# A change to a kernel

A Trainium2 kernel in Tile. Each change is traced through the code before it is run; then its result is given, and at the end why.

## The inputs

From the reference program:

~~~python
D_MODEL = 1024
BATCH = 1
SEQ = 256
DEPTH = 2
CONV_CH = D_MODEL // 4
CONV_WIDTH = 31
MOBA_HEADS = 4
MOBA_HEAD_DIM = D_MODEL // 16
MOBA_WIDTH = MOBA_HEADS * MOBA_HEAD_DIM
MOBA_BLOCK = 256
MOBA_TOPK = 3
MOBA_Q_CHUNK = 64
GLA_HEADS = 4
GLA_WIDTH = D_MODEL // 2
GLA_DV = GLA_WIDTH // GLA_HEADS
GLA_DK = GLA_DV // 2
GLA_GATE_RANK = 16
GLA_TAU = 16.0
GLA_CHUNK = 32
MIX_WIDTH = CONV_CH + MOBA_WIDTH + GLA_WIDTH
D_FF = 2816
FFN_CONV_WIDTH = 3
NORM_EPS = 1e-6
NEG_INF = -1e30
COL_A = 2 * CONV_CH
COL_B = 3 * MOBA_WIDTH
COL_C_Q = GLA_HEADS * GLA_DK
COL_C_K = GLA_HEADS * GLA_DK
COL_C_V = GLA_WIDTH
COL_C_G = GLA_GATE_RANK
COL_C_R = GLA_WIDTH
COL_C = COL_C_Q + COL_C_K + COL_C_V + COL_C_G + COL_C_R
IN_COLS = COL_A + COL_B + COL_C
CTX_LEN = 256
GRID_W = 64
HEAD_DIM = 64
N_HEADS = D_MODEL // HEAD_DIM
NA_HEADS = N_HEADS // 2
WA_HEADS = N_HEADS - NA_HEADS
WA_KV_HEADS = max(1, WA_HEADS // 4)
NA_KH = 8
NA_KW = 16
WA_WINDOW = 128
WA_BLOCK = 128
N_MOD = 9
def setup_inputs(seed=0):
    out = dict(first_inputs(seed))
    for name, value in second_inputs(seed + 1).items():
        if name != "x":
            out[name + "_2"] = value
    return out
def setup_inputs(seed=0):
    import zlib
    import numpy as np
    out = dict(_drawn_inputs(seed))
    spreads = {}
    factors = {'conv_b': 2.856,
     'conv_ln_b': 5.712,
     'ffn_conv_b': 2.914,
     'b_ada_2': 2.778,
     'norm_g_2': 8.0,
     'qk_norm_g_2': 8.0,
     'na_rpb_2': 8.0,
     'wa_sink_2': 8.0}
    for name, (base, spread) in spreads.items():
        noise = np.random.default_rng([zlib.crc32(name.encode()), seed]).standard_normal(out[name].shape)
        drawn = base * np.exp(spread * noise) if base else spread * noise
        out[name] = __import__('jax').numpy.asarray(drawn.astype(out[name].dtype))
    for name, factor in factors.items():
        out[name] = (out[name] * factor).astype(out[name].dtype)
    return out
~~~

## The kernel

This version passes the check below. Parts that the changes do not touch are left out, as marked.

~~~python
import math
from contextlib import ExitStack
import numpy as np
import concourse.bass as bass
import concourse.tile as tile
from concourse import mybir
from concourse._compat import with_exitstack
F32 = mybir.dt.float32
F32R = mybir.dt.float32r
BF16 = mybir.dt.bfloat16
I32 = mybir.dt.int32
AF = mybir.ActivationFunctionType
OP = mybir.AluOpType
AX = mybir.AxisListType
PSUM = bass.MemoryType.PSUM
DEPTH = 2
D = 1024
KT = 8
T1 = 256
T2 = 512
DFF = 2816
NFT = DFF // 128
MASKED = -(2.0 ** 100)
EPS = 1e-6
LN_EPS = 1e-5
def _offsets(sizes):
    cols, off = {}, 0
    for n, k in sizes:
        cols[n] = (off, k)
        off += k
    return cols, off
# ... lines 32 to 35 left out
NG1 = PV1["cw0"][0]
PV2, NPV2 = _offsets([(f"{n}{l}", k) for l in range(DEPTH) for n, k in (("ng", 24), ("qkg", 4))] +
                     [(f"{n}{l}", k) for l in range(DEPTH) for n, k in (("bada", 72), ("sink", 8))] + [("cc", 16)])
NG2 = PV2["bada0"][0]
CA, NCA = _offsets([("o256", 128), ("o128", 128), ("bt", 128), ("suf", 128), ("cmask", 4)])
C32, NC32 = _offsets([("o1024", 128), ("ident", 128), ("blk64", 128), ("perm", 128), ("cos", 256), ("sin", 256)])
CB, NCB = _offsets([("ident", 128), ("causal", 128), ("wa0", 256), ("wa1", 256)])
class Stream:
    def __init__(self, nc, raw, split, items, rb, hb):
        self.nc, self.raw, self.split, self.items = nc, raw, split, items
        self.rb, self.hb = rb, hb
        self.di = self.si = self.gi = self.ndone = 0
        self.raws, self.parts, self.lows = {}, {}, []
    def late(self):
        while self.lows:
            lo, r, h, n = self.lows.pop(0)
            self.nc.vector.tensor_tensor(lo[:, :n], r[:, :n], h[:, :n], op=OP.subtract)
    def fetch(self):
        while self.di < len(self.items) and self.di < self.si + self.rb - len(self.lows):
            src, n = self.items[self.di]
            r = self.raw.tile([128, 1024], F32, name="wraw", tag="wraw", bufs=self.rb)
            self.nc.sync.dma_start(r[:, :n], src)
            self.raws[self.di] = r
            self.di += 1
    def pump(self):
        nc = self.nc
        self.late()
        room = self.si + 2
        while True:
            self.fetch()
            if self.si in self.raws and self.si < min(room, self.ndone + self.hb):
                n = self.items[self.si][1]
                r = self.raws.pop(self.si)
                h = self.split.tile([128, 1024], F32R, name="wh", tag="wh", bufs=self.hb)
                lo = self.split.tile([128, 1024], F32R, name="wl", tag="wl", bufs=self.hb)
                nc.scalar.activation(h[:, :n], r[:, :n], AF.Copy)
                self.lows.append((lo, r, h, n))
                self.parts[self.si] = (h, lo, n)
                self.si += 1
                if len(self.lows) == self.rb:
                    self.late()
                continue
            break
    def get(self, width):
        while self.gi >= self.si:
            self.pump()
        if self.gi >= self.si - len(self.lows):
            self.late()
        h, lo, n = self.parts.pop(self.gi)
        self.gi += 1
        return (h[:, :n].rearrange("p (k f) -> p k f", f=width), lo[:, :n].rearrange("p (k f) -> p k f", f=width))
    def done(self, n=1):
        self.ndone += n
        self.pump()
@with_exitstack
def body(ctx: ExitStack, tc: tile.TileContext, A, out, stop=None):
    nc = tc.nc
    V, S, PE, G = nc.vector, nc.scalar, nc.tensor, nc.gpsimd
    ctx.enter_context(tc.manual_schedule())
    cp = ctx.enter_context(tc.tile_pool(name="cp", bufs=1))
    wk = ctx.enter_context(tc.tile_pool(name="wk", bufs=2))
    raw = ctx.enter_context(tc.tile_pool(name="raw", bufs=1))
    spl = ctx.enter_context(tc.tile_pool(name="spl", bufs=1))
    pools = {}
    def mm_bank():
        return pools["ps"].tile([128, 512], F32, name="mm", tag="mm", bufs=4)
    def ax_bank():
        return pools["ps"].tile([128, 512], F32, name="ax", tag="ax", bufs=pools["nax"])
    items = []
    def whole(ap, n=1024):
        for i in range(ap.shape[0]):
            items.append((ap[i], n))
    def down_items(ap, cuts):
        for d in range(8):
            k0 = 0
            for n in cuts:
                items.append((ap[d, :, k0 * 128:(k0 + n) * 128], n * 128))
                k0 += n
    for l in range(DEPTH):
        whole(A["w1in"][l])
# ... lines 116 to 118 left out
    for l in range(DEPTH):
        for j in range(2):
            if j == 1:
                whole(A["w2k"][l])
                for half in range(2):
                    k0 = 0
                    for n in (3, 3, 2):
                        items.append((A["w2v"][l, half, :, k0 * 320:(k0 + n) * 320], n * 320))
                        k0 += n
                whole(A["w2q"][l])
                whole(A["w2out"][l])
            for half in range(2):
                whole(A["w2up"][l, j, half])
                down_items(A["w2dn"][l, j, half], (6, 5))
    RB, HB = 3, 6
    ADA_M, ADA_F, TAPS = 2, 1, 3
    st = Stream(nc, raw, spl, items, rb=RB, hb=HB)
    S.preload_act_table_set("natural_log_exp_and_others")
    xres = cp.tile([128, KT, T2], F32, name="xres")
    for k in range(0, KT, 2):
        nc.sync.dma_start(xres[:, k:k + 2, T1:], A["xT"][:, k:k + 2, :])
    c32 = cp.tile([128, NC32], F32, name="c32")
    pv2 = cp.tile([128, NPV2], F32, name="pv2")
    cb = cp.tile([128, NCB], BF16, name="cbf")
    epst = cp.tile([128, 2], F32, name="epst")
    V.memset(epst[:, 0:1], EPS)
    V.memset(epst[:, 1:2], LN_EPS)
    def P(name, i=0, n=1):
        if name in PV2:
            return pv2[:, PV2[name][0] + i:PV2[name][0] + i + n]
        return pv1[:, PV1[name][0] + i:PV1[name][0] + i + n]
    def K(name):
        t, (o, k) = (c32, C32[name]) if name in C32 else (ca, CA[name])
        return t[:, o:o + k]
    def KB(name):
        o, k = CB[name]
        return cb[:, o:o + k]
    cs = cp.tile([128, KT, 2], F32, name="cs")
    arow = cp.tile([72, 2, 128], F32, name="arow")
    mods = [cp.tile([128, 2, 72], F32, name=f"mods{l}") for l in range(DEPTH)]
    gains = [cp.tile([128, 2, 3, 8], F32, name=f"gains{l}") for l in range(DEPTH)]
    gates = [cp.tile([128, 2, 3, 8], F32, name=f"gates{l}") for l in range(DEPTH)]
    NAG = 18
    class Ada:
        def __init__(self):
            self.u = 0
            self.loaded = 0
            self.n = DEPTH * NAG * KT
            self.tiles = {}
            self.bank = None
        def load(self):
            while self.loaded < self.n and self.loaded < self.u + 3:
                l, r = divmod(self.loaded, NAG * KT)
                g, k = divmod(r, KT)
                t = p1.tile([128, 512], F32, name="araw", tag="araw", bufs=3)
                nc.sync.dma_start(t, A["w2ada"][l, g, k])
                self.tiles[self.loaded] = t
                self.loaded += 1
        def fill(self, n):
            for _ in range(n):
                if self.u >= self.n:
                    return
                l, r = divmod(self.u, NAG * KT)
                g, k = divmod(r, KT)
                t = self.tiles.pop(self.u)
                if self.bank is None:
                    self.bank = pools["ps"].tile([128, 128], F32, name="adab", tag="adab", bufs=1)
                    V.memset(self.bank, 0.0)
                for j in range(4):
                    PE.matmul(self.bank[32 * j:32 * j + 2, :], cs[:, k, :], t[:, 128 * j:128 * j + 128],
                              start=(k == 0), stop=(k == KT - 1))
                if k == KT - 1:
                    row = wk.tile([128, 128], F32, name="adarow", tag="adarow", bufs=2)
                    S.activation(row, self.bank, AF.Copy)
                    for c in range(2):
                        G.dma_start(arow[4 * g:4 * g + 4, c, :], row[c:c + 97:32, :])
                    if g == NAG - 1:
                        self.finish(l)
                self.u += 1
                self.load()
        def finish(self, l):
            pt = ax_bank()
            for c in range(2):
                PE.transpose(pt[:, 72 * c:72 * c + 72], arow[:, c, :], K("ident")[:72, :72])
            m = mods[l]
            for c in range(2):
                V.tensor_tensor(m[:, c, :], pt[:, 72 * c:72 * c + 72], P(f"bada{l}", 0, 72), op=OP.add)
                for j in range(3):
                    V.scalar_tensor_tensor(gains[l][:, c, j, :], m[:, c, (3 * j + 1) * 8:(3 * j + 2) * 8], 1.0,
                                           P(f"ng{l}", 8 * j, 8), op0=OP.add, op1=OP.mult)
                    V.tensor_scalar(gates[l][:, c, j, :], m[:, c, (3 * j + 2) * 8:(3 * j + 3) * 8],
                                    0.5 if j != 1 else 1.0, None, op0=OP.mult)
        def upto(self, l):
            self.fill((l + 1) * NAG * KT - self.u)
    ada = Ada()
    tables = ["natural_log_exp_and_others"]
    def lnexp():
        if tables[0] is None:
            tables[0] = "natural_log_exp_and_others"
            S.preload_act_table_set(tables[0])
    def other():
        tables[0] = None
    def mm3(o, wh, wl, xh, xl, start, stop):
        PE.matmul(o, wh, xh, start=start, stop=False)
        PE.matmul(o, wh, xl, start=False, stop=False)
        PE.matmul(o, wl, xh, start=False, stop=stop)
    def rs_act(v, t, eps=0):
        w = pools["wk"].tile([128, pools["w"]], F32, name="w", tag="rw", bufs=2)
        lnexp()
        S.activation(w[:, :t], v, AF.Ln, bias=epst[:, eps:eps + 1])
        r = pools["wk"].tile([128, pools["w"]], F32, name="r", tag="r0", bufs=2)
        S.activation(r[:, :t], w[:, :t], AF.Exp, scale=-0.5)
        S.activation(w[:, :t], r[:, :t], AF.Square)
        return w, r
    def rs_dve(v, t, w, r, eps=0):
        V.scalar_tensor_tensor(w[:, :t], v, EPS if eps == 0 else LN_EPS, w[:, :t], op0=OP.add, op1=OP.mult)
        V.scalar_tensor_tensor(r[:, :t], w[:, :t], -3.0, r[:, :t], op0=OP.add, op1=OP.mult)
        return r
    def rs(v, t, eps=0):
        return rs_dve(v, t, *rs_act(v, t, eps), eps)
    def sumsq(acc, src, first):
        if first:
            S.activation(acc, src, AF.Square)
        else:
            q = sq_tile()
            S.activation(q[:, :256], src, AF.Square)
            V.tensor_tensor(acc, acc, q[:, :256], op=OP.add)
    def mean_rs(acc):
        v = ax_bank()
        PE.matmul(v[:, :256], K("o1024"), acc, start=True, stop=True)
        return rs(v[:, :256], 256)
    def sq_tile():
        return pools["wk"].tile([128, pools["w"]], F32, name="sq", tag="sq", bufs=3)
    def split2(h, lo, src):
        S.activation(h, src, AF.Copy)
        V.tensor_tensor(lo, src, h, op=OP.subtract)
    def new_acc(i=0):
        return wk.tile([128, 256], F32, name="acc", tag=f"acc{i}", bufs=1)
    def gemm_f(n, xh, xl, lo, hi):
        banks = []
        for i in range(0, n, 2):
            ch = [st.get(128) for _ in range(min(2, n - i))]
            bk = [mm_bank() for _ in ch]
            for k in range(KT):
                for b, (wh, wl) in zip(bk, ch):
                    mm3(b[:, :hi - lo], wh[:, k, :], wl[:, k, :], xh[:, k, lo:hi], xl[:, k, lo:hi],
                        k == 0, k == KT - 1)
            banks += bk
        return banks
    with ExitStack() as c1:
        p1 = c1.enter_context(tc.tile_pool(name="p1", bufs=1))
        pools["ps"] = c1.enter_context(tc.tile_pool(name="ps1", bufs=1, space=PSUM))
# ... lines 271 to 273 left out
        pv1 = p1.tile([128, NPV1], F32, name="pv1")
        ca = p1.tile([128, NCA], F32, name="ca")
        gmask = p1.tile([128, 128], I32, name="gmask")
# ... lines 277 to 292 left out
        def normed(gname, first=False):
            r = mean_rs(acc)
            xh = p1.tile([128, KT, T1], F32R, name="xh", tag="xh")
            xl = p1.tile([128, KT, T1], F32R, name="xl", tag="xl")
            ys = {}
            for k in range(KT + 1):
                if k < KT:
                    ys[k] = p1.tile([128, T1], F32, name="y", tag="y", bufs=3)
# ... lines 301 to 308 left out
        def add_res(d, bank):
            nonlocal acc
            V.tensor_tensor(xin[:, d, :], bank[:, :T1], xin[:, d, :], op=OP.add)
            if d == 0:
                acc = new_acc()
                S.activation(acc, xin[:, d, :], AF.Square)
                return
            q = sq_tile()
            S.activation(q[:, :T1], xin[:, d, :], AF.Square)
            behind.append(q)
            while len(behind) > (1 if d < 7 else 0):
                V.tensor_tensor(acc, acc, behind.pop(0)[:, :T1], op=OP.add)
        def mixer(mp, l):
            xh, xl = normed(f"gmix{l}", l == 0)
            gw = mp.tile([17, 256], F32, name="gw")
            nc.sync.dma_start(gw, A["gate"][l])
            pg = mp.tile([32, T1], F32, name="pg")
            G.memset(pg, 1.0)
            at = mp.tile([128, 4, 2, 128], F32, name="at")
            G.memset(at, 0.0)
            hc = mp.tile([128, 2, 30 + T1], F32, name="hc")
            G.memset(hc[:, :, 0:30], 0.0)
            S.preload_act_table_set("sigmoid_and_others")
            def glu(ct):
                bv, bg = gemm_f(2, xh, xl, 0, T1)
                sg = p1.tile([128, T1], F32, name="sg", tag="y", bufs=3)
                other()
                S.activation(sg, bg[:, :T1], AF.Sigmoid)
                V.tensor_tensor(hc[:, ct, 30:30 + T1], bv[:, :T1], sg, op=OP.mult)
                st.done(2)
# ... lines 339 to 348 left out
            acv = mp.tile([128, 2, T1], F32, name="acv")
            taps = [(j, ct) for j in range(31) for ct in range(2)]
            def conv(n):
                for _ in range(min(n, len(taps))):
                    j, ct = taps.pop(0)
                    w = P(f"cw{l}", 31 * ct + j)
                    if j == 0:
                        V.tensor_scalar(acv[:, ct, :], hc[:, ct, 0:T1], w, P(f"cb{l}", ct), op0=OP.mult, op1=OP.add)
                    else:
                        V.scalar_tensor_tensor(acv[:, ct, :], hc[:, ct, j:j + T1], w, acv[:, ct, :],
                                               op0=OP.mult, op1=OP.add)
            def ftile(ev, n=TAPS):
                bank = gemm_f(1, xh, xl, 0, T1)[0]
                ev(bank)
                st.done()
                ada.fill(ADA_M)
                conv(n)
            def vtiles(n, parts, width, dst, hooks):
                banks = [mm_bank() for _ in range(2)]
                k = 0
# ... lines 369 to 385 left out
            def pair(tag):
                return mp.tile([128, 512], F32, name=tag, tag=tag)
            def two(t):
                return t.rearrange("p (a b) -> p a b", a=2)
# ... lines 390 to 427 left out
            def within(par):
                a_ps[par] = ax_bank()
                r0, r1 = 64 * par, 64 * par + 64
                for dt in range(2):
                    for tt in range(2):
                        o = dt * 256 + tt * 128
                        PE.matmul(a_ps[par][:, o:o + 128], two(kg)[r0:r1, dt, tt * 128:tt * 128 + 128],
                                  two(qg)[r0:r1, dt, tt * 128:tt * 128 + 128], start=True, stop=True)
            def masked(par):
                m = bass.AP(tensor=gmask.tensor, offset=gmask.offset, ap=[list(gmask.ap[0]), [0, 2], [1, 128]])
                for dt in range(2):
                    V.copy_predicated(at[:, 2 * dt + par], m,
                                      a_ps[par][:, dt * 256:dt * 256 + 256].rearrange("p (t i) -> p t i", t=2))
            kdm = {}
            def parts(tt):
                kdm[tt] = mp.tile([128, 4, 256], F32, name="kdm", tag="kdm")
                for cc in range(4 if tt == 0 else 3):
                    S.activation(kdm[tt][:, cc, :], two(kd)[:, tt, :], AF.Copy, scale=K("cmask")[:, cc:cc + 1])
            pst, mnm = {}, {}
            def m_scores(h):
                j, r0, r1 = h // 2, 64 * (h % 2), 64 * (h % 2) + 64
                q, k = two(mq), two(mk)
                s_ps = ax_bank()
                PE.matmul(s_ps[:, 0:128], q[r0:r1, j, 0:128], k[r0:r1, j, 0:128], start=True, stop=False)
                PE.matmul(s_ps[:, 0:128], KB("ident"), KB("causal"), start=False, stop=True)
                PE.matmul(s_ps[:, 128:384], q[r0:r1, j, 128:256], k[r0:r1, j, :], start=True, stop=False,
                          skip_group_check=True)
                PE.matmul(s_ps[:, 256:384], KB("ident"), KB("causal"), start=False, stop=True, skip_group_check=True)
                pst[h] = s_ps
            MQ = ((0, 128), (128, 384))
            def m_soft(h):
                s_ps = pst[h]
                nm = wk.tile([128, 2], F32, name="nm", tag="nm", bufs=4)
                sm = wk.tile([128, 2], F32, name="sm", tag="sm", bufs=4)
                p = mp.tile([128, 384], F32, name="p", tag="mp", bufs=2)
                for q, (a, b) in enumerate(MQ):
                    V.tensor_reduce(nm[:, q:q + 1], s_ps[:, a:b], axis=AX.X, op=OP.max, negate=True)
                lnexp()
                for q, (a, b) in enumerate(MQ):
                    S.activation(p[:, a:b], s_ps[:, a:b], AF.Exp, bias=nm[:, q:q + 1], accum_out=sm[:, q:q + 1])
                pst[h] = (p, sm)
            def m_scale(h):
                p, sm = pst[h]
                V.reciprocal(sm, sm)
                for q, (a, b) in enumerate(MQ):
                    V.tensor_scalar(p[:, a:b], p[:, a:b], sm[:, q:q + 1], None, op0=OP.mult)
            def m_trans(h):
                p, _ = pst[h]
                t_ps = ax_bank()
                for i in range(3):
                    PE.transpose(t_ps[:, i * 128:i * 128 + 128], p[:, i * 128:i * 128 + 128], K("ident"))
                pst[h] = mp.tile([128, 384], F32, name="pt", tag="mpt", bufs=2)
                S.activation(pst[h], t_ps[:, 0:384], AF.Copy)
            mo = {}
            def m_av(j):
# ... lines 483 to 491 left out
                om = p1.tile([128, T1], F32, name="om", tag="u", bufs=4)
# ... lines 493 to 496 left out
            yh = mp.tile([128, KT, T1], F32R, name="yh")
            yl = mp.tile([128, KT, T1], F32R, name="yl")
            def m_mean(j):
                om, q = mo[j]
                v = ax_bank()
                PE.matmul(v[:, :T1], K("blk64"), q[:, :T1], start=True, stop=True)
                mo[j] = (om, v, rs_act(v[:, :T1], T1))
            def m_norm(j):
                om, v, (w, r) = mo[j]
                r = rs_dve(v[:, :T1], T1, w, r)
                y = p1.tile([128, T1], F32, name="y", tag="y", bufs=3)
                V.scalar_tensor_tensor(y, om, P(f"mobag{l}", j), r[:, :T1], op0=OP.mult, op1=OP.mult)
                split2(yh[:, 2 + j, :], yl[:, 2 + j, :], y)
# ... lines 510 to 514 left out
            vs = mp.tile([128, 2, 512], F32, name="vs")
            sta = mp.tile([128, 2, 8, 128], F32, name="sta")
            dps = {}
            def states(tt):
                for dt in range(2):
                    dps[dt] = ax_bank()
                    for cc in range(4 if tt == 0 else 3):
                        for par in range(2):
                            h = 2 * dt + par
                            PE.matmul(dps[dt][64 * par:64 * par + 64, cc * 128:cc * 128 + 128],
                                      kdm[tt][:, cc, h * 64:h * 64 + 64], vs[:, tt, h * 128:h * 128 + 128],
                                      start=True, stop=True, skip_group_check=True)
            def scan(tt):
                for cc in range(4 if tt == 0 else 3):
                    c = 4 * tt + cc
                    for dt in range(2):
                        d = dps[dt][:, cc * 128:cc * 128 + 128]
                        if c == 0:
                            V.tensor_copy(sta[:, dt, 1, :], d)
                        else:
                            V.scalar_tensor_tensor(sta[:, dt, c + 1, :], sta[:, dt, c, :],
                                                   two(eg)[:, dt, 32 * c + 31:32 * c + 32], d, op0=OP.mult, op1=OP.add)
# ... lines 537 to 564 left out
            def g_sq(par):
                s4 = wk.tile([128, 4], F32, name="s4", tag="s4", bufs=2)
# ... lines 567 to 571 left out
                w4 = wk.tile([128, 4], F32, name="w4", tag="w4", bufs=2)
                r4 = wk.tile([128, 4], F32, name="r4", tag="r4", bufs=2)
# ... lines 574 to 584 left out
            def g_trans(par):
                gps[par] = ax_bank()
                for i in range(4):
                    PE.transpose(gps[par][:, i * 128:i * 128 + 128], on[par][:, i * 128:i * 128 + 128], K("ident"))
            sr = mp.tile([128, 4, T1], F32, name="sr")
            def g_out(par):
                for dt in range(2):
                    h = 2 * dt + par
                    y = p1.tile([128, T1], F32, name="y", tag="y", bufs=3)
                    V.scalar_tensor_tensor(y, gps[par][:, dt * 256:dt * 256 + 256], P(f"glag{l}", h), sr[:, h, :],
                                           op0=OP.mult, op1=OP.mult)
                    split2(yh[:, 4 + h, :], yl[:, 4 + h, :], y)
            def rtile(j):
                ftile(lambda b: S.activation(sr[:, j, :], b[:, :T1], AF.Copy))
# ... lines 599 to 635 left out
            for ct in range(2):
                y = p1.tile([128, T1], F32, name="y", tag="y", bufs=3)
# ... lines 638 to 657 left out
        for l in range(DEPTH):
            with tc.tile_pool(name=f"mp{l}", bufs=1) as mp:
# ... lines 660 to 663 left out
            with ExitStack() as cf:
                fp = cf.enter_context(tc.tile_pool(name=f"fp{l}", bufs=1))
                xh, xl = normed(f"gffn{l}")
                hids = []
                def conv3(bank, t):
                    u = p1.tile([128, T1], F32, name="u", tag="u", bufs=4)
                    w = lambda j: P(f"fcw{l}", 3 * t + j)
                    S.activation(u, bank[:, :T1], AF.Identity, bias=P(f"fcb{l}", t), scale=w(2))
                    V.scalar_tensor_tensor(u[:, 1:], bank[:, 0:T1 - 1], w(1), u[:, 1:], op0=OP.mult, op1=OP.add)
                    V.scalar_tensor_tensor(u[:, 2:], bank[:, 0:T1 - 2], w(0), u[:, 2:], op0=OP.mult, op1=OP.add)
                    return u
                def pair_out(f, bg, bu):
                    ug = conv3(bg, 2 * f)
                    uu = conv3(bu, 2 * f + 1)
                    other()
                    S.activation(ug, ug, AF.Silu)
                    V.tensor_tensor(uu, ug, uu, op=OP.mult)
                    hh = fp.tile([128, T1], F32R, name="hh", tag=f"hh{f}")
                    hl = fp.tile([128, T1], F32R, name="hl", tag=f"hl{f}")
                    split2(hh, hl, uu)
                    hids.append((hh, hl))
                for f in range(2):
                    pair_out(f, *gemm_f(2, xh, xl, 0, T1))
                    st.done(2)
                for f in range(2, NFT):
                    b0 = gemm_f(1, xh, xl, 0, T1)[0]
                    st.done()
                    ada.fill(ADA_F)
                    b1 = gemm_f(1, xh, xl, 0, T1)[0]
                    pair_out(f, b0, b1)
                    st.done()
                    ada.fill(ADA_F)
                for d in range(8):
                    b = mm_bank()
                    k = 0
                    for _ in range(3):
# ... lines 700 to 703 left out
                        st.done()
                        ada.fill(ADA_F)
                    add_res(d, b)
            if stop == f"ffn{l}":
                nc.sync.dma_start(out, xin)
                return
        r = mean_rs(acc)
        ada.upto(DEPTH - 1)
        for k in range(KT):
            V.scalar_tensor_tensor(xres[:, k, T1:], xin[:, k, :], P("gfin", k), r[:, :T1], op0=OP.mult, op1=OP.mult)
        if stop == "block1":
            nc.sync.dma_start(out, xres[:, :, T1:])
            return
    p2 = ctx.enter_context(tc.tile_pool(name="p2", bufs=1))
    pools["ps"] = ctx.enter_context(tc.tile_pool(name="ps2", bufs=1, space=PSUM))
    pools["nax"] = 4
    pools["wk"], pools["w"] = p2, 512
    HALF = ((1, 0, T1), (0, T1, T2))
    accs = [None, None]
    waiting = []
    xh = p2.tile([128, KT, T2], F32R, name="xh2")
    xl = p2.tile([128, KT, T2], F32R, name="xl2")
    def sq_res(h, d):
        _, a, b = HALF[h]
        if d == 0:
            accs[h] = new_acc(h)
            S.activation(accs[h], xres[:, d, a:b], AF.Square)
            return
        q = sq_tile()[:, :256]
        S.activation(q, xres[:, d, a:b], AF.Square)
        waiting.append((h, q))
        while len(waiting) > (0 if d == 7 else 2):
            i, q = waiting.pop(0)
            V.tensor_tensor(accs[i], accs[i], q, op=OP.add)
    def add_res2(h, d, bank, l, j, lo):
        c, a, b = HALF[h]
        V.scalar_tensor_tensor(xres[:, d, a:b], bank[:, a - lo:b - lo], gates[l][:, c, j, d:d + 1], xres[:, d, a:b],
                               op0=OP.mult, op1=OP.add)
    def norm_half(h, l, j):
        c, a, b = HALF[h]
# ... lines 744 to 747 left out
        for k in range(KT + 1):
            if k < KT:
                y = ys[k] = p2.tile([128, 512], F32, name="y2", tag="t2", bufs=3)
                sh = mods[l][:, c, 24 * j + k:24 * j + k + 1]
                V.scalar_tensor_tensor(y[:, :256], xres[:, k, a:b], gains[l][:, c, j, k:k + 1], r[:, :256],
                                       op0=OP.mult, op1=OP.mult)
                S.activation(xh[:, k, a:b], y[:, :256], AF.Identity, bias=sh)
# ... lines 755 to 758 left out
    def first_group(n, lo, l, j):
# ... lines 760 to 774 left out
        return banks
    def down(d0, parts, rhs, l, j, lo, sq, hook):
        nk = sum(parts)
        hs = [h for h in range(2) if HALF[h][1] >= lo]
        end = sq is None
        split = sq and len(hs) == 2
        def fin(h, d, b):
            add_res2(h, d, b, l, j, lo)
            if sq:
                sq_res(h, d)
            if end:
                nc.sync.dma_start(out[:, d, :], xres[:, d, T1:])
        for d in range(d0, 6 if split else 8):
            b = mm_bank()
            k = 0
            for _ in parts:
                wh, wl = st.get(128)
                for kk in range(wh.shape[1]):
                    rh, rl = rhs(k, lo, T2)
                    mm3(b[:, :T2 - lo], wh[:, kk, :], wl[:, kk, :], rh, rl, k == 0, k == nk - 1)
                    k += 1
                if k < nk:
                    st.done()
            for h in hs:
                fin(h, d, b)
            st.done()
        if not split:
            hook()
            return
        ch = {d: [st.get(128) for _ in parts] for d in (6, 7)}
        banks = {d: mm_bank() for d in (6, 7)}
        for h in range(2):
            _, a, c = HALF[h]
            for d in (6, 7):
                k = 0
                for wh, wl in ch[d]:
                    for kk in range(wh.shape[1]):
                        if (h, d, k) == (1, 6, nk // 2):
                            hook()
                        rh, rl = rhs(k, a, c)
                        mm3(banks[d][:, a - lo:c - lo], wh[:, kk, :], wl[:, kk, :], rh, rl, k == 0, k == nk - 1)
                        k += 1
                fin(h, d, banks[d])
                if h == 1:
                    st.done(len(parts))
    NH = NFT // 2
    def ffn2(fp, l, j, lo, hook):
        t = T2 - lo
        end = (l, j) == (DEPTH - 1, 1)
        def pair_out(bg, bu):
            g = p2.tile([128, 512], F32, name="g2", tag="t2", bufs=3)
            other()
            S.activation(g[:, :t], bg[:, :t], AF.Silu)
            V.tensor_tensor(g[:, :t], g[:, :t], bu[:, :t], op=OP.mult)
            hh = fp.tile([128, 512], F32R, name="hh2", tag="hh2", bufs=NH + 1)
            hl = fp.tile([128, 512], F32R, name="hl2", tag="hl2", bufs=NH + 1)
            split2(hh[:, :t], hl[:, :t], g[:, :t])
            return hh, hl
        for half in range(2):
            hids = []
            f0 = 0
            if half == 0:
                banks = first_group(4, lo, l, 2 * j)
                for i in range(2):
                    hids.append(pair_out(banks[2 * i], banks[2 * i + 1]))
                    st.done(2)
                f0 = 2
            for _ in range(f0, NH):
                b0 = gemm_f(1, xh, xl, lo, T2)[0]
                st.done()
                b1 = gemm_f(1, xh, xl, lo, T2)[0]
                hids.append(pair_out(b0, b1))
                st.done()
            if half == 1 and not end:
                lnexp()
            down(0, (6, 5), lambda k, a, b: (hids[k][0][:, a - lo:b - lo], hids[k][1][:, a - lo:b - lo]), l, 2 * j, lo,
                 False if half == 0 else None if end else True, hook if half == 1 else (lambda: None))
    def attention(ap, l, hook):
        last = l == DEPTH - 1
        qlo = T1 if last else 0
        t = T2 - qlo
        qkg = ap.tile([128, 2], F32, name="qkg")
        for i in range(2):
            V.tensor_scalar(qkg[:, i:i + 1], P(f"qkg{l}", 2 * i), 0.125, None, op0=OP.mult)
        kT = ap.tile([128, 5, T2], F32, name="kT")
        va = ap.tile([128, 4, 640], F32, name="va")
        def qk_norm(bank, t, gain, dst, rope):
# ... lines 862 to 865 left out
            def mean():
                state["v"] = ax_bank()
                PE.matmul(state["v"][:, :t], K("blk64"), q[:, :t], start=True, stop=True)
                state["rs"] = rs_act(state["v"][:, :t], t)
            def mul():
                r = rs_dve(state["v"][:, :t], t, *state["rs"])
                V.tensor_tensor(dst, dst, r[:, :t], op=OP.mult)
            xd = dst[:, t - 256:t]
            def turn():
                state["p"] = ax_bank()
                PE.matmul(state["p"][:, :256], K("perm"), xd, start=True, stop=True)
                V.tensor_tensor(xd, xd, K("cos"), op=OP.mult)
            def add():
                a = p2.tile([128, 512], F32, name="rp", tag="t2", bufs=3)
                V.tensor_tensor(a[:, :256], state["p"][:, :256], K("sin"), op=OP.mult)
                V.tensor_tensor(xd, xd, a[:, :256], op=OP.add)
            return [mean, mul] + ([turn, add] if rope else [])
        banks = first_group(4, 0, l, 1)
        for i in range(4):
# ... lines 885 to 894 left out
        def k_start(i):
            kn[i] = qk_norm(kT[:, i, :], T2, P(f"qkg{l}", 1 if i < 4 else 3), kT[:, i, :], i == 4)
        for i in range(5):
            todo += [lambda i=i: k_start(i)] + [lambda i=i, s=s: kn[i][s]() for s in range(2 if i < 4 else 4)]
        def side(n):
            for _ in range(min(n, len(todo))):
                todo.pop(0)()
        for half in range(2):
# ... lines 903 to 921 left out
        def load_bias(j, hh):
            if j < 4:
                tb = ap.tile([128, 2, 256], F32, name="rpb", tag="rpb", bufs=3)
                G.dma_start(tb, A["rpb"][l, 2 * j + hh])
                rpb[j, hh] = tb
# ... lines 927 to 946 left out
        def soft(u):
            na = u.j < 4
            u.nm = wk.tile([128, 2], F32, name="nm", tag="nm", bufs=4)
            u.sm = wk.tile([128, 2], F32, name="sm", tag="sm", bufs=4)
            u.p = ap.tile([128, 512], F32, name="p2", tag="p2", bufs=3)
# ... lines 952 to 960 left out
            if not na:
                u.es = wk.tile([128, 2], F32, name="es", tag="es", bufs=4)
                S.activation(u.es[:, :n], u.nm[:, :n], AF.Exp, bias=sink)
        def scale(u):
            n = len(u.segs)
            if u.j >= 4:
                V.tensor_tensor(u.sm[:, :n], u.sm[:, :n], u.es[:, :n], op=OP.add)
            V.reciprocal(u.sm[:, :n], u.sm[:, :n])
            for i, (a, b) in enumerate(u.segs):
                V.tensor_scalar(u.p[:, a:b], u.p[:, a:b], u.sm[:, i:i + 1], None, op0=OP.mult)
        def trans(u):
# ... lines 972 to 974 left out
            if u.qt is None:
                pt = ap.tile([128, 2, 256], F32, name="ptc", tag="ptc", bufs=2)
# ... lines 977 to 979 left out
            else:
                if u.qt == 0:
                    pts[u.j, u.hh, "x"] = ap.tile([128, 4, 256], F32, name="ptx", tag="ptx", bufs=2)
# ... lines 983 to 988 left out
        def vcol(j, hh):
            return (2 * j + hh) * 64 if j < 4 else 512 + hh * 64
        ys = ap.tile([128, 6, T2], F32, name="yatt")
# ... lines 992 to 1006 left out
        def products():
            for j in range(8):
# ... lines 1009 to 1014 left out
                qT = ap.tile([128, 512], F32, name="qT", tag="qT", bufs=3)
# ... lines 1016 to 1038 left out
        def run(n):
            for _ in range(n):
                if next(gen, None) == "wait":
                    return
        for _ in range(8):
# ... lines 1044 to 1085 left out
        for _ in range(4):
            tick(None, 2)
        for _ in gen:
# ... lines 1089 to 1094 left out
    for l in range(DEPTH):
        last = l == DEPTH - 1
        qlo = T1 if last else 0
        with tc.tile_pool(name=f"f{l}0", bufs=1) as fp:
# ... lines 1099 to 1102 left out
        with tc.tile_pool(name=f"at{l}", bufs=1) as ap:
# ... lines 1104 to 1107 left out
        with tc.tile_pool(name=f"f{l}1", bufs=1) as fp:
# ... lines 1109 to 1112 left out
def _cols(v):
    return np.ascontiguousarray(v.reshape(-1, 128).T)
def _tiles(w, width=128):
    k, n = w.shape
    return np.ascontiguousarray(
        w.reshape(k // 128, 128, n // width, width).transpose(2, 1, 0, 3)).reshape(n // width, 128, -1)
# ... lines 1119 to 1148 left out
def na_index():
    q = (np.arange(128)[:, None] + 128 * np.arange(2)[None])[..., None]
    k = np.arange(256)
    row = k // 64 - q // 64 + 7
    qc, kc = q % 64, k % 64
    c0 = np.clip(qc - 8, 0, 48)
    return row, np.where((kc >= c0) & (kc < c0 + 16), kc - qc + 15, 31)
def pack(i):
# ... lines 1157 to 1163 left out
    for l in range(DEPTH):
# ... lines 1165 to 1170 left out
        c1[f"fcb{l}"] = _cols(g["ffn_conv_b"][l][fcols])
        c2[f"ng{l}"] = np.concatenate([_cols(g["norm_g_2"][l, j]) for j in range(3)], 1)
        c2[f"bada{l}"] = _cols(g["b_ada_2"][l])
        c2[f"qkg{l}"] = np.stack([np.tile(g["qk_norm_g_2"][l, j], 2) for j in range(4)], 1)
        c2[f"sink{l}"] = np.broadcast_to(g["wa_sink_2"][l][None], (128, 8))
    c1["gfin"] = _cols(g["final_g"])
    c2["cc"] = np.stack([_cols(g["c_2"][0]), _cols(g["c_ctx_2"])], 2).reshape(128, 16)
    a["pv1"], a["pv2"] = np.concatenate([c1[n] for n in PV1], 1), np.concatenate([c2[n] for n in PV2], 1)
    a["ca"], a["c32"], a["cbf"], a["gmask"] = constants()
    a["gate"] = np.stack([np.concatenate([g["gla_gate_w"][l], g["gla_gate_b"][l][None]], 0) for l in range(DEPTH)])
    a["rpb"] = np.pad(g["na_rpb_2"], ((0, 0), (0, 0), (0, 0), (0, 1)), constant_values=MASKED)[(...,) + na_index()]
    w1 = []
    for l in range(DEPTH):
        w = g["w_in"][l]
        gq, gk, gv, gg, gr = 1280, 1536, 1792, 2304, 2320
        ft = lambda c: _tiles(w[:, c:c + 128])
        o = [ft(0), ft(256), ft(128), ft(384)]
        o += [_tiles(np.concatenate([w[:, gg:gg + 16], w[:, gq:gq + 112]], 1))]
        o += [ft(gq), ft(gq + 128), ft(gk), ft(gk + 128), ft(512), ft(768)]
        o += [_tiles(w[:, 1024:1280], 256).reshape(128, 2, 1024).transpose(1, 0, 2)]
        o += [_tiles(w[:, gv:gv + 512], 512).reshape(128, 4, 1024).transpose(1, 0, 2)]
        o += [ft(640), ft(896), _tiles(w[:, gr:gr + 512])]
        w1.append(np.concatenate(o, 0))
    a["w1in"] = np.stack(w1)
    a["w1out"] = np.stack([_tiles(g["w_out"][l]) for l in range(DEPTH)])
    a["w1up"] = np.stack([_tiles(g["ffn_w_up"][l][:, fcols]) for l in range(DEPTH)])
    a["w1dn"] = np.stack([_tiles(g["ffn_w_down"][l]) for l in range(DEPTH)])
    h64 = np.arange(64)
    qcols = np.concatenate([np.arange(512)] + [512 + h * 64 + h64 for j in range(4) for h in (j, j + 4)])
    a["w2q"] = np.stack([_tiles(g["w_in_2"][l][:, qcols]) for l in range(DEPTH)])
    kcols = np.concatenate([np.arange(1024, 1536), np.arange(2048, 2176)])
    vcols = np.concatenate([np.arange(1536, 2048), np.arange(2176, 2304)])
    a["w2k"] = np.stack([_tiles(g["w_in_2"][l][:, kcols]) for l in range(DEPTH)])
    a["w2v"] = np.stack([_tiles(g["w_in_2"][l][:, vcols], 320) for l in range(DEPTH)])
    a["w2out"] = np.stack([_tiles(g["w_out_2"][l][qcols]) for l in range(DEPTH)])
    up, dn = [], []
    for l in range(DEPTH):
        for j in range(2):
            w = _tiles(g["w_ffn_up_2"][l, j][:, fcols])
            up.append(w.reshape(2, 22, 128, 1024))
            d = g["w_ffn_down_2"][l, j].reshape(2, DFF // 2, D)
            dn.append(np.stack([_tiles(d[h]) for h in range(2)]))
    a["w2up"] = np.stack(up).reshape(DEPTH, 2, 2, 22, 128, 1024)
    a["w2dn"] = np.stack(dn).reshape(DEPTH, 2, 2, 8, 128, 11 * 128)
    wa = g["w_ada_2"].reshape(DEPTH, 8, 128, 18, 512)
    a["w2ada"] = np.ascontiguousarray(wa.transpose(0, 3, 1, 2, 4))
    return a
_STOP = None
def kernel(**inputs):
    import concourse.bacc as _bacc
    from concourse.bass_utils import run_bass_kernel_spmd as _run
    nc = _bacc.Bacc("TRN2", target_bir_lowering=False, num_devices=1)
    arrays, aps = {}, {}
    for name, a in pack(inputs).items():
        a = np.ascontiguousarray(a)
        arrays[f"in_{name}"] = a
        aps[name] = nc.dram_tensor(f"in_{name}", a.shape, mybir.dt.from_np(a.dtype), kind="ExternalInput").ap()
    out = nc.dram_tensor("out_0", (128, KT, T1), F32, kind="ExternalOutput").ap()
    with tile.TileContext(nc) as tc:
        body(tc, aps, out, _STOP)
    r = _run(nc, [arrays], core_ids=[0])
    o = r.results[0]["out_0"]
    return np.ascontiguousarray(o.transpose(1, 0, 2).reshape(D, T1).T)[None]
~~~

## The check

Each version is built for the chip and then run in the instruction-level simulator with its race detector on. The run must end, and the outputs must be finite and agree with the reference within bounds. A version can fail by a data race, a semaphore race, a deadlock, NaN or inf, wrong values, a read of memory that it has not written, or a refusal by the build. The simulator fills memory that was never written with NaN and refuses most reads of bytes that still belong to an earlier tile. Tile gives a tile its slot at its first write; tiles of one tag take their slots in the order in which the code first writes them, while other ready work may be reordered; a deadlock over slots is found when the kernel is built.

## Change 1, to the kernel above

~~~diff
--- before.py
+++ after.py
@@ -52,7 +52,7 @@
             self.nc.vector.tensor_tensor(lo[:, :n], r[:, :n], h[:, :n], op=OP.subtract)
     def fetch(self):
         while self.di < len(self.items) and self.di < self.si + self.rb - len(self.lows):
-            src, n = self.items[self.di]
+            src, n, _ = self.items[self.di]
             r = self.raw.tile([128, 1024], F32, name="wraw", tag="wraw", bufs=self.rb)
             self.nc.sync.dma_start(r[:, :n], src)
             self.raws[self.di] = r
@@ -64,8 +64,13 @@
         while True:
             self.fetch()
             if self.si in self.raws and self.si < min(room, self.ndone + self.hb):
-                n = self.items[self.si][1]
+                _, n, use = self.items[self.si]
                 r = self.raws.pop(self.si)
+                if use is not None:
+                    use(r)
+                    self.parts[self.si] = None
+                    self.si += 1
+                    continue
                 h = self.split.tile([128, 1024], F32R, name="wh", tag="wh", bufs=self.hb)
                 lo = self.split.tile([128, 1024], F32R, name="wl", tag="wl", bufs=self.hb)
                 nc.scalar.activation(h[:, :n], r[:, :n], AF.Copy)
@@ -77,8 +82,14 @@
                 continue
             break
     def get(self, width):
-        while self.gi >= self.si:
-            self.pump()
+        while True:
+            while self.gi >= self.si:
+                self.pump()
+            if self.parts[self.gi] is not None:
+                break
+            self.parts.pop(self.gi)
+            self.gi += 1
+            self.ndone += 1
         if self.gi >= self.si - len(self.lows):
             self.late()
         h, lo, n = self.parts.pop(self.gi)
@@ -104,12 +115,12 @@
     items = []
     def whole(ap, n=1024):
         for i in range(ap.shape[0]):
-            items.append((ap[i], n))
+            items.append((ap[i], n, None))
     def down_items(ap, cuts):
         for d in range(8):
             k0 = 0
             for n in cuts:
-                items.append((ap[d, :, k0 * 128:(k0 + n) * 128], n * 128))
+                items.append((ap[d, :, k0 * 128:(k0 + n) * 128], n * 128, None))
                 k0 += n
     for l in range(DEPTH):
         whole(A["w1in"][l])
@@ -123,13 +134,18 @@
                 for half in range(2):
                     k0 = 0
                     for n in (3, 3, 2):
-                        items.append((A["w2v"][l, half, :, k0 * 320:(k0 + n) * 320], n * 320))
+                        items.append((A["w2v"][l, half, :, k0 * 320:(k0 + n) * 320], n * 320, None))
                         k0 += n
                 whole(A["w2q"][l])
                 whole(A["w2out"][l])
+            first = len(items)
             for half in range(2):
                 whole(A["w2up"][l, j, half])
                 down_items(A["w2dn"][l, j, half], (6, 5))
+            if l == 0:
+                for i in range(36):
+                    items.insert(first + 8 + i * 62 // 36 + i,
+                                 (A["w2ada"][36 * j + i], 1024, lambda r, i=36 * j + i: cond(i, r)))
     RB, HB = 3, 6
     ADA_M, ADA_F, TAPS = 2, 1, 3
     st = Stream(nc, raw, spl, items, rb=RB, hb=HB)
@@ -159,27 +175,36 @@
     gains = [cp.tile([128, 2, 3, 8], F32, name=f"gains{l}") for l in range(DEPTH)]
     gates = [cp.tile([128, 2, 3, 8], F32, name=f"gates{l}") for l in range(DEPTH)]
     NAG = 18
+    conds = {}
+    def cond_start(pool):
+        c = conds["c"] = pool.tile([128, 2, D], F32, name="cbc")
+        conds["junk"] = pool.tile([128, D], BF16, name="junk")
+        for i in range(2):
+            nc.sync.dma_start(c[:, i, :], A["crow"][i:i + 1, :].to_broadcast([128, D]))
+            S.activation(c[:, i, :], c[:, i, :], AF.Silu)
+    def cond(i, r):
+        for c in range(2):
+            V.scalar_tensor_tensor(conds["junk"], r, 1.0, conds["c"][:, c, :], op0=OP.mult, op1=OP.mult,
+                                   accum_out=mods[1][:, c, i:i + 1])
     class Ada:
         def __init__(self):
             self.u = 0
             self.loaded = 0
-            self.n = DEPTH * NAG * KT
+            self.n = NAG * KT
             self.tiles = {}
             self.bank = None
         def load(self):
             while self.loaded < self.n and self.loaded < self.u + 3:
-                l, r = divmod(self.loaded, NAG * KT)
-                g, k = divmod(r, KT)
+                g, k = divmod(self.loaded, KT)
                 t = p1.tile([128, 512], F32, name="araw", tag="araw", bufs=3)
-                nc.sync.dma_start(t, A["w2ada"][l, g, k])
+                nc.sync.dma_start(t, A["w1ada"][g, k])
                 self.tiles[self.loaded] = t
                 self.loaded += 1
         def fill(self, n):
             for _ in range(n):
                 if self.u >= self.n:
                     return
-                l, r = divmod(self.u, NAG * KT)
-                g, k = divmod(r, KT)
+                g, k = divmod(self.u, KT)
                 t = self.tiles.pop(self.u)
                 if self.bank is None:
                     self.bank = pools["ps"].tile([128, 128], F32, name="adab", tag="adab", bufs=1)
@@ -193,23 +218,23 @@
                     for c in range(2):
                         G.dma_start(arow[4 * g:4 * g + 4, c, :], row[c:c + 97:32, :])
                     if g == NAG - 1:
-                        self.finish(l)
+                        self.finish()
                 self.u += 1
                 self.load()
-        def finish(self, l):
+        def finish(self):
             pt = ax_bank()
             for c in range(2):
                 PE.transpose(pt[:, 72 * c:72 * c + 72], arow[:, c, :], K("ident")[:72, :72])
-            m = mods[l]
-            for c in range(2):
-                V.tensor_tensor(m[:, c, :], pt[:, 72 * c:72 * c + 72], P(f"bada{l}", 0, 72), op=OP.add)
-                for j in range(3):
-                    V.scalar_tensor_tensor(gains[l][:, c, j, :], m[:, c, (3 * j + 1) * 8:(3 * j + 2) * 8], 1.0,
-                                           P(f"ng{l}", 8 * j, 8), op0=OP.add, op1=OP.mult)
-                    V.tensor_scalar(gates[l][:, c, j, :], m[:, c, (3 * j + 2) * 8:(3 * j + 3) * 8],
-                                    0.5 if j != 1 else 1.0, None, op0=OP.mult)
-        def upto(self, l):
-            self.fill((l + 1) * NAG * KT - self.u)
+            ada_out(0, [pt[:, 72 * c:72 * c + 72] for c in range(2)])
+    def ada_out(l, src):
+        m = mods[l]
+        for c in range(2):
+            V.tensor_tensor(m[:, c, :], src[c], P(f"bada{l}", 0, 72), op=OP.add)
+            for j in range(3):
+                V.scalar_tensor_tensor(gains[l][:, c, j, :], m[:, c, (3 * j + 1) * 8:(3 * j + 2) * 8], 1.0,
+                                       P(f"ng{l}", 8 * j, 8), op0=OP.add, op1=OP.mult)
+                V.tensor_scalar(gates[l][:, c, j, :], m[:, c, (3 * j + 2) * 8:(3 * j + 3) * 8],
+                                0.5 if j != 1 else 1.0, None, op0=OP.mult)
     ada = Ada()
     tables = ["natural_log_exp_and_others"]
     def lnexp():
@@ -708,7 +733,7 @@
                 nc.sync.dma_start(out, xin)
                 return
         r = mean_rs(acc)
-        ada.upto(DEPTH - 1)
+        ada.fill(ada.n)
         for k in range(KT):
             V.scalar_tensor_tensor(xres[:, k, T1:], xin[:, k, :], P("gfin", k), r[:, :T1], op0=OP.mult, op1=OP.mult)
         if stop == "block1":
@@ -821,6 +846,9 @@
     def ffn2(fp, l, j, lo, hook):
         t = T2 - lo
         end = (l, j) == (DEPTH - 1, 1)
+        if l == 0:
+            other()
+            cond_start(fp)
         def pair_out(bg, bu):
             g = p2.tile([128, 512], F32, name="g2", tag="t2", bufs=3)
             other()
@@ -845,6 +873,8 @@
                 b1 = gemm_f(1, xh, xl, lo, T2)[0]
                 hids.append(pair_out(b0, b1))
                 st.done()
+            if half == 1 and (l, j) == (0, 1):
+                ada_out(1, [mods[1][:, c, :] for c in range(2)])
             if half == 1 and not end:
                 lnexp()
             down(0, (6, 5), lambda k, a, b: (hids[k][0][:, a - lo:b - lo], hids[k][1][:, a - lo:b - lo]), l, 2 * j, lo,
@@ -1212,8 +1242,10 @@
             dn.append(np.stack([_tiles(d[h]) for h in range(2)]))
     a["w2up"] = np.stack(up).reshape(DEPTH, 2, 2, 22, 128, 1024)
     a["w2dn"] = np.stack(dn).reshape(DEPTH, 2, 2, 8, 128, 11 * 128)
-    wa = g["w_ada_2"].reshape(DEPTH, 8, 128, 18, 512)
-    a["w2ada"] = np.ascontiguousarray(wa.transpose(0, 3, 1, 2, 4))
+    wa = g["w_ada_2"]
+    a["w1ada"] = np.ascontiguousarray(wa[0].reshape(8, 128, 18, 512).transpose(2, 0, 1, 3))
+    a["w2ada"] = np.ascontiguousarray(wa[1].T).reshape(72, 128, D)
+    a["crow"] = np.stack([g["c_2"][0], g["c_ctx_2"]])
     return a
 _STOP = None
 def kernel(**inputs):
~~~

### Trace

1. The diff, in order.
   - `fetch`: items become 3-tuples.
   - `pump`: an item with a `use` hands its raw tile (tag `wraw`, 3 slots) to `use(r)`, stores `parts[si] = None` and advances `si`, with no `wh`/`wl` tile.
   - `get`: skips `None` parts, adding 1 to `gi` and `ndone`.
   - `whole`, `down_items` and the `w2v` loop append `None`.
   - For `l == 0`, 36 extra items go into each of the two feed-forward ranges.
   - `cond_start` makes `cbc` [128,2,1024] F32 and `junk` [128,1024] BF16; `cond` writes one column of `mods[1]` by `accum_out`.
   - `Ada` shrinks to layer 0 and reads `w1ada`; `ada_out(l, src)` is split out of `finish`.
   - `ada.upto` becomes `ada.fill(ada.n)`.
   - `ffn2` calls `cond_start(fp)` for `l == 0`, and `ada_out(1, ...)` at `half == 1` of `(0, 1)`, before `down`.
   - `pack`: `w1ada`, a transposed `w2ada` (72,128,1024) and `crow`.

2. Tuples and raw slots. Every printed append carries three fields. `fetch` allows `di < si + 3 - len(lows)`. Live raw tiles are `di - si` fetched plus `len(lows)` held, so at most 3. A cond item in between: lows holds item 0, the cond at 1 is used, si = 2, so di may reach 4. Items 2 and 3 plus item 0 are live, which makes three, and the cond's slot is the free one. The pending subtraction of item 0 does not depend on item 3's load, so no cycle forms.

3. Can `get` return a `lo` whose subtraction has not been emitted? The test `self.gi >= self.si - len(self.lows)` assumes that lows are the last positions. With lows = [real at p] and a cond at p+1, si = p+2, and gi = p passes the test as "not late". That needs gi within 2 of si right after a pump. In the `ffn2` loops each `done` pumps at most 2 items, while there is at most one cond between two ordinary items (spacing 62/36 = 1.72). The lead therefore returns to about 6 on each `done`. After `first_group` and the two `done(2)` calls, si has room up to 10 against gi of 4 in local positions. In the split part of `down` four gets follow in a row, but those are ordinary items 72 to 75, and the last cond stands before 68. No printed trip brings gi that close.

4. Insert positions. One half has 22 up tiles and 8 × 2 = 16 down pieces, so 38; two halves give o0 to o75. Half 1's up tiles are o38 to o59 and its down pieces o60 to o75. Cond i lands at `first + 8 + i*62//36 + i`, which is just before ordinary item 8 + i*62//36, because i conds are already in front.
   - i = 0: before o8.
   - i = 18: 31, before o39.
   - i = 30: 1860//36 = 51, before o59.
   - i = 31: 1922//36 = 53, before o61.
   - i = 32: 55, before o63.
   - i = 33: 56, before o64.
   - i = 34: 58, before o66.
   - i = 35: 60, before o68.

   So five conds of each range lie inside half 1's down pieces.

5. Is `conds["c"]` set before the first cond? On entering `ffn2`, all earlier items are done and si is at most first + 6. Cond 0 is at first + 8, so it cannot be emitted before `cond_start`. For j = 0 the last cond precedes o68, and `get` must step over it before o68, inside the same `fp` pool. The lifetime of `cbc` holds.

6. Operands of `cond`. `r` and `cbc` are SBUF F32 [128,1024], both starting at partition 0. The output is BF16 in SBUF and the accumulator is an F32 [128,1] column. VectorE computes in fp32, as the Trainium skill's page on VectorE states, so the narrow `junk` is discarded data only. Row i of `w2ada` at partition p is column 128·i + p of `wa[1]`, and the sum over 1024 against silu(c) is the wanted dot product. `crow` is loaded by a row broadcast, and the in-place Silu runs after `other()`. Context order (0 = `c_2`, 1 = `c_ctx_2`) matches `cc`.

7. `ada_out(1, ...)` reads `mods[1][:, c, :]`, all 72 columns. Which of them have a writer by then? Columns 0 to 35 come from j = 0, all emitted. For j = 1 the call stands after the up loop of half 1 and before `down`. The last statement before it is `st.done()` for o59. Cond 30 was counted when `get` skipped it, so `ndone` equals the position of o60; call it N.
   `pump` emits only `si < min(room, self.ndone + self.hb)`, so positions N to N+5 at the very most:
   N = o60, N+1 = c31, N+2 = o61, N+3 = o62, N+4 = c32, N+5 = o63.
   c33 stands at N+6 and is outside the bound. c34 and c35 are later still.
   Columns 36 + 33 = 69, 70 and 71 have no instruction issued when `ada_out` reads them.

8. Could later code repair this, or could the order be changed so that the read sees those columns? In program order the accumulator writes of 69 to 71 follow the read-modify-write `V.tensor_tensor(m[:, c, :], src[c], P("bada1"...))`. A tracked dependency makes them wait for it, not the reverse. Both are VectorE instructions under `tc.manual_schedule()`. `mods[1]` comes from `cp` (bufs=1, own name). `finish`, which used to fill layer 1, now passes 0 to `ada_out`, and nothing else printed writes `mods[1]`. So the bytes are never written, and the simulator has NaN there.

9. Where it goes. For j = 2, `gates[1][:, c, 2, :]` takes columns 64 to 71, so its entries 5, 6 and 7 come from columns 69 to 71, and `tensor_scalar` spreads the NaN. `add_res2` with `j = 2`, layer 1, d = 5, 6, 7 would put it into `xres` and `out`. The later `cond` writes refresh only `mods`, without bias; `gates` is not recomputed. The failing read is met already at `ada_out`.

10. Remaining places. `Ada` for layer 0 keeps 18 × 8 loads and one `finish`. `ada.fill(ada.n)` runs until u reaches 144, then returns. The `w1ada` index `[g, k]` matches the transpose (2, 0, 1, 3) of (8,128,18,512). `lnexp()` after `ada_out` is unaffected. Partly left out: `first_group`, `norm_half`, `attention` internals; they do not move the bound of step 7, since `ndone` at the call equals the items consumed.

11. Weighing. One fault is certain on every schedule: columns 69 to 71 of `mods[1]` are read before any write, because conds 33 to 35 sit beyond the six-item lookahead. The possible fault of step 3 does not arise on printed paths. The read is of never-written memory; its symptom would be NaN if it were reported only by value. The forecast is a refusal or report of an unwritten read, with NaN as the nearest alternative label.

Verdict before the run: it reads memory that it has not written, or goes out of bounds (chance of passing: 3 in 100).

### Result

The version read memory that it had not written, or went out of bounds.

~~~text
RuntimeError: Attempt to read data for sbuf tensor mods1_84 (id: 14) accessed memory that's partially uninitialized
~~~

## Trying a fix

Step 7 found this fault: the uninitialized part of `mods1` in the message is columns 69 to 71, which `ada_out` reads before their conds are emitted. The repair must run `ada_out(1, ...)` after all 72 conds and before the hook likely reads layer 1's modulation.

~~~diff
--- before.py
+++ after.py
@@ -847,4 +847,8 @@
         t = T2 - lo
         end = (l, j) == (DEPTH - 1, 1)
+        def last_hook():
+            if (l, j) == (0, 1):
+                ada_out(1, [mods[1][:, c, :] for c in range(2)])
+            hook()
         if l == 0:
             other()
@@ -874,10 +878,8 @@
                 hids.append(pair_out(b0, b1))
                 st.done()
-            if half == 1 and (l, j) == (0, 1):
-                ada_out(1, [mods[1][:, c, :] for c in range(2)])
             if half == 1 and not end:
                 lnexp()
             down(0, (6, 5), lambda k, a, b: (hids[k][0][:, a - lo:b - lo], hids[k][1][:, a - lo:b - lo]), l, 2 * j, lo,
-                 False if half == 0 else None if end else True, hook if half == 1 else (lambda: None))
+                 False if half == 0 else None if end else True, last_hook if half == 1 else (lambda: None))
     def attention(ap, l, hook):
         last = l == DEPTH - 1
~~~

In the split path of `down` the hook runs after `st.get` has taken o72 to o75, while the last cond stands before o68, so every column has its writer by then. Until the hook, only `gates[0]` is read, and no tile is added. The risk is in code after this point that the first run never reached, such as wrong values in layer 1 or a left-out reader. A pass is likely. Chance of passing: 84 in 100.

The patched version passed the check.

The run confirms that `ada_out(1, ...)` is safe once it stands directly before `hook()`; the patched version was not run on a chip. It cures the fault and keeps all 72 conds. The message gives no columns: 69 to 71 come from step 7's count. That the hook reads layer 1's modulation is a guess at left-out lines. The insert spacing `i * 62 // 36` is another place to mend.

## Why change 1 failed

The rule, from the stated check, is that a version can fail by a read of memory that it has not written, so what a VectorE instruction reads must already have been written. Here the last cond must be issued before the call that reads its column. By the code a chip would be harmed: it would compute `gates[1]` entries 5 to 7 of j = 2 from stale bytes, and nothing recomputes them. In the starting kernel `finish(l)` ran only at `g == NAG - 1`, with every column taken from the transposes.

The trace in hindsight. The forecast was right. Step 7 decided it, on the placements of step 4, and both recount correctly.

Step 8 is false in "So the bytes are never written": conds 33 to 35 write those columns later. They are unwritten only at the read.

The first result confirms an unwritten read of `mods[1]`, without naming columns or the reading instruction, and the pass of the patched version fits the ordering that step 7 found missing. The spread to `out` in step 9 was not run. Step 3 rests partly on the left-out `first_group`. The trace named no second fault, and the patched version showed none.

To carry over. When work is spread as extra items through a prefetched stream, compute the position of the last extra item and how far the stream has issued at the point where the result is read. An item beyond the largest lookahead is certainly missing; one within it must still be shown to have been issued before that read.
